# Attention value transposes batched two blocks per PSUM bank, with the attention step timetable shifted

A Trainium2 kernel in Tile, reviewed for correctness before it was run.

## The reference

~~~python
import jax, jax.numpy as jnp
from jax import lax
import numpy as np
D_MODEL = 1024
BATCH = 1
SEQ = 1024
DEPTH = 1
EPS = 1e-6
GMLP_WIDTH = 768
GMLP_GROUPS = 4
GMLP_GROUP_DIM = GMLP_WIDTH // GMLP_GROUPS
GMLP_CHUNK = 128
HEAD_DIM = 64
HEADS_PER_GROUP = 4
DILATED_GROUPS = ((128, 1), (512, 4), (2048, 16))
N_ATTN_GROUPS = 3
N_ATTN_HEADS = N_ATTN_GROUPS * HEADS_PER_GROUP
ATTN_WIDTH = N_ATTN_HEADS * HEAD_DIM
ATTN_OUT_WIDTH = HEADS_PER_GROUP * HEAD_DIM
ATTN_BLOCK = 128
ROPE_THETA = 500000.0
ROT_DIM = HEAD_DIM // 4
N_BRANCHES = 2
IN_WIDTH = 2 * GMLP_WIDTH + 3 * ATTN_WIDTH + N_BRANCHES * D_MODEL
D_FF = 2816
CONV_WIDTH = 3
kernel_name = "hybrid_gmlp_dilated_attn_convffn"
def rms_norm(x, g):
    xf = x.astype(jnp.float32)
    y = xf * lax.rsqrt(jnp.mean(xf * xf, axis=-1, keepdims=True) + EPS)
    return (y * g.astype(jnp.float32)).astype(x.dtype)
def apply_partial_rope(t, cos, sin):
    half = ROT_DIM // 2
    rot = t[..., :ROT_DIM].astype(jnp.float32)
    t1, t2 = rot[..., :half], rot[..., half:]
    rotated = jnp.concatenate([t1 * cos - t2 * sin, t1 * sin + t2 * cos], axis=-1)
    return jnp.concatenate([rotated.astype(t.dtype), t[..., ROT_DIM:]], axis=-1)
def chunked_spatial_gating(z, norm_g, w_s, b_s):
    b, s, _ = z.shape
    u, v = z[..., :GMLP_WIDTH], z[..., GMLP_WIDTH:]
    v = rms_norm(v, norm_g)
    n_chunks = s // GMLP_CHUNK
    vg = v.reshape(b, n_chunks, GMLP_CHUNK, GMLP_GROUPS, GMLP_GROUP_DIM)
    causal = jnp.tril(jnp.ones((GMLP_CHUNK, GMLP_CHUNK), dtype=bool))
    w = jnp.where(causal[None], w_s, jnp.zeros_like(w_s))
    mixed = jnp.einsum('gts,bcsgd->bctgd', w, vg) + b_s.T[None, None, :, :, None]
    return u * mixed.reshape(b, s, GMLP_WIDTH)
def banded_window_attention(q, k, v, steps):
    n, l, h, dh = q.shape
    nb = -(-l // ATTN_BLOCK)
    pad = nb * ATTN_BLOCK - l
    def blocks(t):
        t = jnp.pad(t, ((0, 0), (0, pad), (0, 0), (0, 0)))
        return t.reshape(n, nb, ATTN_BLOCK, h, dh)
    def with_prev(t):
        prev = jnp.pad(t, ((0, 0), (1, 0), (0, 0), (0, 0), (0, 0)))[:, :-1]
        return jnp.concatenate([prev, t], axis=2)
    qb = blocks(q)
    kc = with_prev(blocks(k))
    vc = with_prev(blocks(v))
    scores = jnp.einsum('nbqhd,nbkhd->nbhqk', qb, kc,
                        preferred_element_type=jnp.float32) * (HEAD_DIM ** -0.5)
    qi = jnp.arange(ATTN_BLOCK)[:, None]
    ki = jnp.arange(2 * ATTN_BLOCK)[None, :]
    dist = ATTN_BLOCK + qi - ki
    band = (dist >= 0) & (dist <= steps)
    first_ok = (jnp.arange(nb)[:, None, None] > 0) | (ki[None] >= ATTN_BLOCK)
    valid = band[None] & first_ok
    scores = jnp.where(valid[None, :, None], scores, -jnp.inf)
    m = jnp.max(scores, axis=-1, keepdims=True)
    p = jnp.exp(scores - m)
    den = jnp.sum(p, axis=-1, keepdims=True)
    out = jnp.einsum('nbhqk,nbkhd->nbqhd', (p / den).astype(v.dtype), vc)
    lse = (m + jnp.log(den))[..., 0]
    lse = lse.transpose(0, 1, 3, 2).reshape(n, nb * ATTN_BLOCK, h)[:, :l]
    out = out.reshape(n, nb * ATTN_BLOCK, h, dh)[:, :l]
    return out, lse
def dilated_mixture_attention(q, k, v):
    b, s = q.shape[:2]
    outs, lses = [], []
    for g, (window, dil) in enumerate(DILATED_GROUPS):
        lo, hi = g * HEADS_PER_GROUP, (g + 1) * HEADS_PER_GROUP
        sub = s // dil
        def to_residue(t):
            t = t[:, :, lo:hi].reshape(b, sub, dil, HEADS_PER_GROUP, HEAD_DIM)
            return t.transpose(0, 2, 1, 3, 4).reshape(b * dil, sub, HEADS_PER_GROUP, HEAD_DIM)
        o, lse = banded_window_attention(to_residue(q), to_residue(k), to_residue(v), window // dil)
        o = o.reshape(b, dil, sub, HEADS_PER_GROUP, HEAD_DIM).transpose(0, 2, 1, 3, 4)
        lse = lse.reshape(b, dil, sub, HEADS_PER_GROUP).transpose(0, 2, 1, 3)
        outs.append(o.reshape(b, s, HEADS_PER_GROUP, HEAD_DIM))
        lses.append(lse.reshape(b, s, HEADS_PER_GROUP))
    o_all = jnp.stack(outs, axis=3)
    alpha = jax.nn.softmax(jnp.stack(lses, axis=-1), axis=-1)
    mixed = jnp.einsum('bshg,bshgd->bshd', alpha.astype(o_all.dtype), o_all)
    return mixed.reshape(b, s, ATTN_OUT_WIDTH)
def causal_depthwise_conv(a, w, bias):
    s = a.shape[1]
    a_pad = jnp.pad(a, ((0, 0), (CONV_WIDTH - 1, 0), (0, 0)))
    y = a_pad[:, 0:s] * w[0]
    for j in range(1, CONV_WIDTH):
        y = y + a_pad[:, j:j + s] * w[j]
    return y + bias
def setup_inputs(seed: int = 0) -> dict:
    key = jax.random.key(seed)
    ks = jax.random.split(key, 16)
    f32 = jnp.float32
    nrm = lambda k, shape, scale: jax.random.normal(k, shape, f32) * scale
    return {
        "x": nrm(ks[0], (BATCH, SEQ, D_MODEL), 1.0),
        "positions": jnp.broadcast_to(jnp.arange(SEQ, dtype=jnp.int32), (BATCH, SEQ)),
        "mix_norm_g": 1.0 + nrm(ks[1], (DEPTH, D_MODEL), 0.02),
        "w_in": nrm(ks[2], (DEPTH, D_MODEL, IN_WIDTH), D_MODEL ** -0.5),
        "gmlp_norm_g": 1.0 + nrm(ks[3], (DEPTH, GMLP_WIDTH), 0.02),
        "w_spatial": nrm(ks[4], (DEPTH, GMLP_GROUPS, GMLP_CHUNK, GMLP_CHUNK), GMLP_CHUNK ** -0.5),
        "b_spatial": 1.0 + nrm(ks[5], (DEPTH, GMLP_GROUPS, GMLP_CHUNK), 0.1),
        "w_branch_a": nrm(ks[6], (DEPTH, GMLP_WIDTH, D_MODEL), GMLP_WIDTH ** -0.5),
        "w_branch_b": nrm(ks[7], (DEPTH, ATTN_OUT_WIDTH, D_MODEL), ATTN_OUT_WIDTH ** -0.5),
        "w_out": nrm(ks[8], (DEPTH, D_MODEL, D_MODEL), D_MODEL ** -0.5),
        "ffn_norm_g": 1.0 + nrm(ks[9], (DEPTH, D_MODEL), 0.02),
        "w_up": nrm(ks[10], (DEPTH, D_MODEL, 2 * D_FF), D_MODEL ** -0.5),
        "conv_w": nrm(ks[11], (DEPTH, CONV_WIDTH, D_FF), CONV_WIDTH ** -0.5),
        "conv_b": nrm(ks[12], (DEPTH, D_FF), 0.01),
        "w_down": nrm(ks[13], (DEPTH, D_FF, D_MODEL), D_FF ** -0.5),
        "final_norm_g": 1.0 + nrm(ks[14], (D_MODEL,), 0.02),
    }
def reference(x, positions, mix_norm_g, w_in, gmlp_norm_g, w_spatial, b_spatial,
              w_branch_a, w_branch_b, w_out, ffn_norm_g, w_up, conv_w, conv_b,
              w_down, final_norm_g):
    b, s, _ = x.shape
    inv_freq = ROPE_THETA ** (-jnp.arange(0, ROT_DIM, 2, dtype=jnp.float32) / ROT_DIM)
    ang = positions.astype(jnp.float32)[..., None] * inv_freq
    cos = jnp.cos(ang)[:, :, None, :]
    sin = jnp.sin(ang)[:, :, None, :]
    splits = [2 * GMLP_WIDTH, 2 * GMLP_WIDTH + ATTN_WIDTH,
              2 * GMLP_WIDTH + 2 * ATTN_WIDTH, 2 * GMLP_WIDTH + 3 * ATTN_WIDTH]
    for layer in range(DEPTH):
        h = rms_norm(x, mix_norm_g[layer])
        proj = h @ w_in[layer]
        z_a, q, k, v, gate_logits = jnp.split(proj, splits, axis=-1)
        y_a = chunked_spatial_gating(jax.nn.gelu(z_a, approximate=False),
                                     gmlp_norm_g[layer], w_spatial[layer], b_spatial[layer])
        q = apply_partial_rope(q.reshape(b, s, N_ATTN_HEADS, HEAD_DIM), cos, sin)
        k = apply_partial_rope(k.reshape(b, s, N_ATTN_HEADS, HEAD_DIM), cos, sin)
        v = v.reshape(b, s, N_ATTN_HEADS, HEAD_DIM)
        y_b = dilated_mixture_attention(q, k, v)
        gates = jax.nn.sigmoid(gate_logits.reshape(b, s, N_BRANCHES, D_MODEL))
        merged = gates[:, :, 0] * (y_a @ w_branch_a[layer]) + gates[:, :, 1] * (y_b @ w_branch_b[layer])
        x = x + merged @ w_out[layer]
        h2 = rms_norm(x, ffn_norm_g[layer])
        up = h2 @ w_up[layer]
        a, val = up[..., :D_FF], up[..., D_FF:]
        a = causal_depthwise_conv(a, conv_w[layer], conv_b[layer])
        x = x + (jax.nn.gelu(a, approximate=False) * val) @ w_down[layer]
    return rms_norm(x, final_norm_g)
_drawn_inputs = setup_inputs
def setup_inputs(seed=0):
    import zlib
    import numpy as np
    out = dict(_drawn_inputs(seed))
    spreads = {}
    factors = {'mix_norm_g': 4.562,
     'gmlp_norm_g': 8.0,
     'ffn_norm_g': 11.238,
     'conv_b': 31.624,
     'final_norm_g': 8.244}
    for name, (base, spread) in spreads.items():
        noise = np.random.default_rng([zlib.crc32(name.encode()), seed]).standard_normal(out[name].shape)
        drawn = base * np.exp(spread * noise) if base else spread * noise
        out[name] = __import__('jax').numpy.asarray(drawn.astype(out[name].dtype))
    for name, factor in factors.items():
        out[name] = (out[name] * factor).astype(out[name].dtype)
    return out
~~~

## The kernel before

This version passed the check below.

Parts that the change does not touch are left out, as marked.

~~~python
from contextlib import ExitStack
from fractions import Fraction
import numpy as np
import concourse.bass as bass
import concourse.tile as tile
from concourse import mybir
from concourse._compat import with_exitstack
from concourse.masks import make_identity
F32 = mybir.dt.float32
F32R = mybir.dt.float32r
BF16 = mybir.dt.bfloat16
I32 = mybir.dt.int32
AF = mybir.ActivationFunctionType
ALU = mybir.AluOpType
PSUM = bass.MemoryType.PSUM
DRAM = bass.MemoryType.DRAM
P = 128
S = 1024
D = 1024
NB = S // P
KT = D // P
HALF = 512
GW = 768
NCT = GW // P
NH = 4
HD = 64
DFF = 2816
NFF = DFF // P
EPS = 1e-6
NEG = -1.0e30
ROT = 16
OFF_U, OFF_V, OFF_Q, OFF_K, OFF_VV, OFF_G = 0, 768, 1536, 2304, 3072, 3840
GROUPS = (1, 2, 0)
FIRST = 2
UW = NH * HD + 2 * NH
KSLOTS = 2
INV_FREQ = [float(np.float32(500000.0 ** (-i / ROT))) for i in range(0, ROT, 2)]
def inv_two_pi_parts(n):
# ... lines 39 to 43 left out
    for i in range(n):
        unit = Fraction(1, 2 ** (14 + 12 * i))
        c = (rest / unit).__floor__()
        parts.append(float(c * unit))
        rest -= c * unit
    return parts
def input_pairs():
# ... lines 51 to 55 left out
    for p in range(3):
        pairs.append(("zv", p))
        cols += run(OFF_V + 256 * p, 256)
    for g in GROUPS:
# ... lines 60 to 65 left out
    for dt in (0, 1, 2, 3, "zu", 4, 5, 6, 7):
        if dt == "zu":
            for p in range(3):
                pairs.append(("zu", p))
                cols += run(OFF_U + 256 * p, 256)
        else:
            pairs.append(("ga", dt))
            cols += run(OFF_G + P * dt, P) + run(OFF_G + D + P * dt, P)
    return pairs, cols
# ... lines 75 to 93 left out
):
# ... lines 95 to 101 left out
    const = ctx.enter_context(tc.tile_pool(name="const", bufs=1))
    small = ctx.enter_context(tc.tile_pool(name="small", bufs=4))
    r_stack, g0_stack = ExitStack(), ExitStack()
    rpool = r_stack.enter_context(tc.tile_pool(name="rpool", bufs=1, side="right"))
    g0pool = g0_stack.enter_context(
        tc.tile_pool(name="g0pool", bufs=1, side="right", reuse_waits="tile")
    )
    ps_acc = ctx.enter_context(tc.tile_pool(name="ps_acc", bufs=3, space=PSUM))
    ps_tr = ctx.enter_context(tc.tile_pool(name="ps_tr", bufs=2, space=PSUM))
    dram = ctx.enter_context(tc.tile_pool(name="dram", bufs=1, space=DRAM))
    R = rpool.tile([P, 16, 1024], F32R, name="R")
    G1 = rpool.tile([P, 8, 1024], F32R, name="G1")
    G0 = g0pool.tile([P, 8, 1024], F32R, name="G0")
    ident = const.tile([P, P], F32, name="ident")
    mhalf = const.tile([P, 1], F32, name="mhalf")
    chan = const.tile([P, 8 + NCT + 4 * NFF + KT], F32, name="chan")
    lower, upper = slice(0, HALF), slice(HALF, D)
    QK = KT // 2
    NK = NFF // 2
# ... lines 121 to 124 left out
    def acc_tile(name):
        return ps_acc.tile([P, HALF], F32, name=name, tag="acc")
    def tr_tile(name):
        return ps_tr.tile([P, HALF], F32, name=name, tag="tr")
    def f32(ap):
        return ap.bitcast(F32)
    PASSES = ((0, 0), (0, 1), (1, 0))
    HIGH_FIRST = [(w, a, kt) for w, a in ((0, 0), (1, 0), (0, 1)) for kt in range(D // P // 2)]
    waiting = []
    written = [False]
    def to_parts(hi, lo, src, lo_eng):
        nc.scalar.activation(hi, src, AF.Copy)
        fn = lambda: lo_eng.tensor_tensor(lo, src, f32(hi), ALU.subtract)
        if written[0] and lo_eng is nc.vector:
            waiting.append(fn)
        else:
            fn()
    def low(n):
        for _ in range(min(n, len(waiting))):
            waiting.pop(0)()
    def write_order():
# ... lines 146 to 148 left out
        )
        written[0] = True
        return stack
    def end_order(stack):
        low(len(waiting))
        written[0] = False
        stack.close()
    def rms_scale(name, src, width, junk):
        ms = small.tile([P, 1], F32, name=f"ms_{name}", tag="ms")
        nc.scalar.activation(junk, src, AF.Square, accum_out=ms)
        me = small.tile([P, 1], F32, name=f"me_{name}", tag="me")
        nc.gpsimd.tensor_scalar(me, ms, 1.0 / width, EPS, ALU.mult, ALU.add)
        rs = small.tile([P, 1], F32, name=f"rs_{name}", tag="rs")
        nc.gpsimd.tensor_tensor(rs, me, mhalf, ALU.pow)
        return rs
    def load_broadcast(dst, src):
        nc.sync.dma_start(dst, src.partition_broadcast(P).rearrange("q o d -> q (o d)"))
    clock = [0]
    pending = {}
    def after(lag, fn):
        pending.setdefault(clock[0] + lag, []).append(fn)
    def tick():
        clock[0] += 1
        for fn in pending.pop(clock[0], []):
            fn()
    def drain():
        while pending:
            tick()
    pe_order = ExitStack()
    pe_order.enter_context(tc.manual_schedule(engines={mybir.EngineType.PE}))
    left = {}
    def left_parts(rows_of, name, src, part):
        arena, row = rows_of[name]
# ... lines 182 to 186 left out
    PAIRS, _ = input_pairs()
    NP_IN = len(PAIRS)
    w_stack, c_in, cx_stack, x_stack = ExitStack(), ExitStack(), ExitStack(), ExitStack()
    yc = w_stack.enter_context(tc.tile_pool(name="yc", bufs=1))
    wt = w_stack.enter_context(tc.tile_pool(name="wt", bufs=5))
    cpool = c_in.enter_context(tc.tile_pool(name="cpool", bufs=1))
    cxp = cx_stack.enter_context(tc.tile_pool(name="cxp", bufs=1))
    xp = x_stack.enter_context(tc.tile_pool(name="xp", bufs=1))
    ps_d_stack = ExitStack()
    ps_d = ps_d_stack.enter_context(tc.tile_pool(name="ps_d0", bufs=3, space=PSUM))
    YC = yc.tile([P, 2, 1024], F32, name="YC")
    X = xp.tile([P, 8, 1024], F32, name="X")
    C = [cpool.tile([P, 2, 1024], F32, name=f"C{i}") for i in range(2)]
    C.append(cxp.tile([P, 2, 1024], F32, name="C2"))
    OPS_IN = 4
    IN_ROWS = {
# ... lines 203 to 207 left out
    def in_load(n, which):
        st = wt.tile([P, KT, P], F32, name=f"wr_{n}_{which}", tag="wr")
# ... lines 210 to 230 left out
    def in_sums(n, name):
        summed.add((n, name))
        weight_sums(
            raws[n, 0], raws.get((n, 1)), in_t3, n, name,
            lambda: wt.tile([P, HALF], F32, name=f"wt3_{n}", tag="t3", bufs=1), nc.vector,
        )
    def in_split(n, name):
# ... lines 238 to 242 left out
        return (
            lambda: nc.scalar.activation(op[:, 0], src, AF.Copy),
            lambda: nc.vector.tensor_tensor(op[:, 1], src, f32(op[:, 0]), ALU.subtract),
        )
# ... lines 247 to 252 left out
    ORDERED = 18
# ... lines 254 to 259 left out
    def in_ahead(i, far, look):
        while in_ready["load"] < min(i + far, len(in_order)):
            n, name = in_order[in_ready["load"]]
            if name == "P1" or name == "P6":
                in_load(n, int(name == "P6"))
            in_ready["load"] += 1
        while in_ready["op"] < min(i + look, len(in_order)):
            in_op(*in_order[in_ready["op"]])
            in_ready["op"] += 1
# ... lines 269 to 271 left out
    swap0 = wt.tile([P, S], F32, name="ones", tag="swap", bufs=1)
# ... lines 273 to 285 left out
    for k in range(QK):
        t = wt.tile([P, KT, P], F32, name=f"wr_lead_{k}", tag="wr")
# ... lines 288 to 304 left out
    nc.vector.memset(ones, 1.0)
    make_identity(nc, ident)
    warm = acc_tile("warm")
    def warm_up(n):
        for _ in range(n):
            nc.tensor.matmul(warm[:, :P], ident, ident, start=True, stop=True)
    mss, rss = {}, {}
    gate = small.tile([P, 1], F32, name="gate", tag="gate", bufs=1)
    def square_row(h, b):
        if b == 0:
            mss[h] = small.tile([P, 4], F32, name=f"ms_x{h}", tag="ms4", bufs=2)
# ... lines 316 to 318 left out
    def root(h):
        me = small.tile([P, 4], F32, name=f"me_x{h}", tag="me4", bufs=2)
        rs = rss[h] = small.tile([P, 4], F32, name=f"rs_x{h}", tag="rs4", bufs=2)
# ... lines 322 to 326 left out
    def diagonal(h):
        for b in range(4):
            dg, rs = dgs[h][:, b * P : (b + 1) * P], rss[h][:, b : b + 1]
            nc.vector.tensor_scalar(dg, ident, rs, (-1.0, 1.0)[h], ALU.mult, ALU.mult)
    def spread(h):
        bc = tr_tile(f"rs_bc{h}")
        for b in range(4):
            bs = slice(b * P, (b + 1) * P)
            nc.tensor.matmul(bc[:, bs], ones, dgs[h][:, bs], start=True, stop=True)
        return bc
    def quarter(i, j, kt):
        return X[:, j * QK + kt, (lower, upper)[i]]
    NEGATED = ("A11", "A12", "S3", "S4")
    Z = YC.rearrange("p i (a t) -> p (i a) t", a=2)
    QUARTERS = {"A11": (0, 0), "A12": (0, 1), "A22": (1, 1), "S2": (0, 0), "S3": (1, 0), "S4": (0, 1)}
    def pair_of(k, i, j):
        return X[:, j * QK + 2 * k : j * QK + 2 * k + 2, (lower, upper)[i]]
    def in_left(name, k):
# ... lines 345 to 350 left out
        if name in NEGATED:
            return (
                lambda: nc.scalar.activation(hi, src, AF.Copy, scale=-1.0),
                lambda: nc.vector.scalar_tensor_tensor(
                    lo, src, -1.0, f32(hi), ALU.mult, ALU.subtract
                ),
            )
        return (
            lambda: nc.scalar.activation(hi, src, AF.Copy),
            lambda: nc.vector.tensor_tensor(lo, src, f32(hi), ALU.subtract),
        )
# ... lines 362 to 367 left out
    U_ROWS = {(0, 0): (R, 4), (0, 1): (R, 8), (1, 0): (G1, 0), (1, 1): (G0, 4)}
    raw_x = {}
    def raw_left(h, kt, n=2):
# ... lines 371 to 376 left out
        return (
            lambda: nc.scalar.activation(hi, xs, AF.Copy),
            lambda: nc.vector.tensor_tensor(lo, xs, f32(hi), ALU.subtract),
        )
# ... lines 381 to 410 left out
    FUNC = {"zv": AF.Gelu, "zu": AF.Gelu}
    LEFT = {"P1": "A11", "P2": "A12", "P6": "S2", "P7": "S3", "P5": "S1", "P4": "A22", "P3": "S4"}
    SHARED = {"P2": "P1", "P4": "P7", "P3": "P5"}
    in_banks = {}
    held = []
    def in_product(n, name):
# ... lines 417 to 421 left out
        else:
            acc = ps_d.tile([P, HALF], F32, name=f"in_{n}_{name}", tag="dn")
        in_banks[n, name] = acc
        op = in_ops.pop((n, name))
        for i, (w, a, kt) in enumerate(HIGH_FIRST):
            nc.tensor.matmul(
                acc, op[:, w, kt, :], left[LEFT[name], kt][:, a, :],
                start=opened and i == 0,
                stop=i == len(HIGH_FIRST) - 1,
                skip_group_check=not opened,
            )
            if i % 6 == 5:
                tick()
        if (n, name) == (FIRST, "P4"):
            held.append(lambda: in_evict(n, name, acc))
        else:
            in_evict(n, name, acc)
            while held:
                held.pop()()
    def in_evict(n, name, acc):
        kind, _ = PAIRS[n]
        func = FUNC.get(kind, AF.Copy)
        src = in_turn(n, acc)
        c11, c12, c21, c22 = (c_half(n, i, h) for h in range(2) for i in range(2))
        add = nc.vector.tensor_tensor
        def final(i, h, t):
            if func != AF.Copy:
                nc.scalar.activation(t, t, func)
            in_final(n, i, h)
        if name == "P1":
            nc.scalar.activation(c12, src, AF.Copy)
        elif name == "P6":
            add(c12, c12, src, ALU.add)
# ... lines 455 to 468 left out
    LEAD_ROWS = ((G1, 4), (G0, 0))
# ... lines 470 to 473 left out
    def lead_parts(kt, cs=slice(0, HALF)):
        hi, lo, src = lead_op(kt, 0, cs), lead_op(kt, 1, cs), lead_w[kt][:, cs]
        gain = chan[:, kt : kt + 1]
        return (
            lambda: nc.scalar.activation(hi, src, AF.Copy, scale=gain),
            lambda: nc.vector.scalar_tensor_tensor(
                lo, src, gain, f32(hi), ALU.mult, ALU.subtract
            ),
        )
    def lead_pass(b, kt, p, cs=slice(0, HALF)):
        if b not in lead_banks:
            name = f"pl_{b}"
            lead_banks[b] = (
                acc_tile(name) if b in (3, 4, 5) else ps_d.tile([P, HALF], F32, name=name, tag="dn")
            )
        w, a = PASSES[p]
        h, c = divmod(b, 4)
        nc.tensor.matmul(
            lead_banks[b][:, cs], raw_x[h, kt][:, a, c * P : (c + 1) * P], lead_op(kt, w, cs),
            start=kt == 0 and p == 0 and cs.start == 0,
            stop=kt == KT - 1 and p == 2,
            skip_group_check=True,
        )
    def lead_step(blocks, kt, cs=slice(0, HALF)):
# ... lines 498 to 507 left out
    mixd = dram.tile([NCT, P, S], F32, name="mixd")
    gated = dram.tile([2, KT, P, S], F32, name="gated")
    qkd = {(g, o): dram.tile([256, S], F32, name=f"{o}d{g}") for g in GROUPS for o in "qk"}
    zv = {}
    def in_final(n, i, h):
        kind, p = PAIRS[n]
        ct = c_tile(n)
        hs = slice(h * HALF, (h + 1) * HALF)
        if kind == "zv":
            if (i, h) in ((0, 1), (1, 0)):
                for bb in range(2):
                    after(5 + bb if h else 4 + bb, lambda b=4 * h + 2 * bb: turn_v(ct, b))
            if (i, h) == (1, 0):
                for b in range(NB):
                    after(7 + 2 * b, lambda b=b: norm_v(b))
                    after(12 + 2 * b, lambda b=b: spatial(b))
        elif kind == "qa":
            if (i, h) == (1, 0):
                turned(n)
                for r, o in ((0, "q"), (64, "k")):
                    nc.sync.dma_start(qkd[p, o][64:128, :], ct[r : r + 64, 1, :])
        elif kind == "qc":
            if (i, h) == (1, 0):
                for t, o in enumerate("qk"):
                    nc.sync.dma_start(qkd[p, o][128:256, :], ct[:, t, :])
        elif kind == "v":
            if (i, h) == (1, 0):
                attention(p, ct)
        elif kind == "ga":
            nc.sync.dma_start(gated[i, p, :, hs], ct[:, i, hs])
        else:
            c = 2 * p + i
            ys = ya[:, c, hs]
            nc.vector.tensor_tensor(ys, ys, ct[:, i, hs], ALU.mult)
    def turn_v(ct, b):
        pt = tr_tile(f"vt_{b}")
        for k in range(4):
            o = (b + k // 2) * P
            nc.tensor.transpose(pt[:, k * P : (k + 1) * P], ct[:, k % 2, o : o + P], ident)
        nc.scalar.activation(
            zv["V"][:, b : b + 2], pt.rearrange("p (b c) -> p b c", b=2), AF.Copy
        )
    ms_lead = small.tile([P, NB], F32, name="ms_lead", tag="ms8", bufs=1)
# ... lines 551 to 558 left out
    def norm_v(b):
        v = zv["V"][:, b]
        ms = small.tile([P, 1], F32, name=f"ms_v{b}", tag="ms")
        nc.scalar.activation(zv["junk"], v, AF.Square, accum_out=ms)
        me = small.tile([P, 1], F32, name=f"me_v{b}", tag="me")
        nc.gpsimd.tensor_scalar(me, ms, 1.0 / GW, None, ALU.mult)
        nc.gpsimd.tensor_tensor(me, me, ms_lead[:, b : b + 1], ALU.add)
        rs = small.tile([P, 1], F32, name=f"rs_v{b}", tag="rs")
        nc.gpsimd.tensor_tensor(rs, me, mhalf, ALU.pow)
        def scale():
            for t in (lead_value(b), v):
                nc.vector.tensor_scalar(t, t, rs, None, ALU.mult)
        after(2, scale)
    def spatial(b):
        wspT, b_bc = zv["wspT"], zv["b_bc"]
# ... lines 574 to 581 left out
        for c in order:
# ... lines 583 to 586 left out
            if c % 3 == 1:
                for s in range(2):
                    hs = slice(s * 64, s * 64 + 64)
                    nc.tensor.matmul(
                        acc[hs], v[:, hs], wspT[:, (c * 2 + s) // 3, :], start=True, stop=True
                    )
            else:
                nc.tensor.matmul(acc, v, wspT[:, c * 2 // 3, :], start=True, stop=True)
        for c in order:
            v, acc = place(c)
# ... lines 597 to 605 left out
    def open_zv():
        zp = zv["pool"]
        zv["V"] = zp.tile([P, NB, 256], F32, name="V")
        zv["C"] = [zp.tile([P, 2, 1024], F32, name=f"C{i}") for i in (3, 4)]
        lent = zp.tile([P, P], F32, name="junk_v")
        zv["junk"] = lent.bitcast(BF16)
        b_bc = zv["b_bc"] = zp.tile([P, NCT, P], F32, name="b_bc")
# ... lines 613 to 618 left out
        wspT = zv["wspT"] = zp.tile([P, 4, P], F32, name="wspT")
# ... lines 620 to 630 left out
    def turned(n):
        sw = wt.tile([P, S], F32, name=f"swap_{n}", tag="swap", bufs=1)
# ... lines 633 to 635 left out
        def rope():
# ... lines 637 to 648 left out
            for r, o, d0 in ((0, "q", 0), (32, "k", 0), (64, "q", 32), (96, "k", 32)):
                nc.sync.dma_start(qkd[g, o][d0 : d0 + 32, :], t[r : r + 32])
        after(12, rope)
    scratch = {g: dram.tile([S, UW], F32, name=f"scr{g}") for g in (1, 2)}
    def scratch_rows(g, T):
# ... lines 654 to 657 left out
    class Attend:
        def __init__(self, g, T, vts):
            self.g, self.T, self.vts = g, T, vts
            self.has_prev = (g == 0 and T > 0) or (g == 1 and T % 2 == 1)
            self.slot = T % KSLOTS
# ... lines 663 to 668 left out
        def load(self):
            got = []
            for o in "qk":
                t = at.tile([P, NH, P], F32, name=f"{o}_{self.name}", tag="qk", bufs=3)
                src = qkd[self.g, o][:, self.T * P : (self.T + 1) * P]
                src = src.rearrange("(d h) t -> d h t", h=NH)
                for half in range(2):
                    nc.sync.dma_start(t[half * 64 : half * 64 + 64], src)
                got.append(t)
            self.q_raw, self.k_raw = got
        def turn(self):
            qs = self.qs = at.tile([P, NH, P], F32R, name=f"qs_{self.name}", tag="qs", bufs=1)
            nc.scalar.activation(qs, self.q_raw, AF.Copy)
            nc.vector.tensor_tensor(
                qs[64:P], self.q_raw[64:P], f32(qs[64:P]), ALU.subtract
            )
            to_parts(kring[:, self.slot, 0], kring[:, self.slot, 1], self.k_raw, nc.vector)
        def score(self):
            name = self.name
            sc = ps_x.tile([P, 2, 2, 256], F32, name=f"sc_{name}", tag="sc")
            s0, s1 = (t % KSLOTS for t in self.halves)
            for h in range(NH):
                dst = sc[:, h % 2, h // 2, :]
                if self.has_prev:
                    for part in range(2):
                        keys = kring[:, s0 : s1 + 1 : s1 - s0, part, h, :]
                        nc.tensor.matmul(
                            dst, self.qs[:, h, :], keys, start=part == 0, stop=part == 1
                        )
                else:
                    nc.tensor.matmul(dst, self.qs[:, h, :], kring[:, s0, :, h, :], start=True, stop=True)
            lo = 0 if self.has_prev else P
            st = at.tile([P, UW], F32, name=f"st_{name}", tag="st", bufs=2)
            mx = small.tile([P, NH], F32, name=f"mx_{name}", tag="mx")
            pr_t = at.tile([P, NH, 256], F32, name=f"pr_{name}", tag="pr", bufs=2)
# ... lines 704 to 735 left out
        def turn_p(self):
            pT = at.tile([P, NH * 2, P], F32, name=f"pT_{self.name}", tag="pT", bufs=1)
            for q in range(0, len(self.blocks), 4):
                pp = tr_tile(f"pp_{self.name}_{q}")
                for i, (h, s) in enumerate(self.blocks[q : q + 4]):
                    nc.tensor.transpose(
                        pp[:, i * P : (i + 1) * P], self.pr[:, h, s * P : (s + 1) * P], ident
                    )
                dst = pT[:, q : q + 4, :]
                src = pp.rearrange("p (i t) -> p i t", i=4)
                if q == 0:
                    nc.scalar.activation(dst, src, AF.Copy)
                else:
                    nc.vector.tensor_copy(dst, src)
            self.pT = pT
        def product(self):
            pu = ps_x.tile([P, 256], F32, name=f"pu_{self.name}", tag="pu")
            n = len(self.parts)
            for i, (h, s) in enumerate(self.blocks):
                vt = self.vts[self.halves[s]]
                nc.tensor.matmul(
                    pu[:, h * HD : (h + 1) * HD],
                    self.pT[:, i, :],
                    vt[:, h * HD : (h + 1) * HD],
                    start=i % n == 0,
                    stop=i % n == n - 1,
# ... lines 762 to 767 left out
        def combine(self, pu):
            T, st = self.T, self.st
            others = []
            for g in (1, 2):
                t = at.tile([P, UW], F32, name=f"ld_{g}_{T}", tag=f"ld{g}", bufs=1)
                nc.sync.dma_start(t, scratch[g][T * P : (T + 1) * P, :])
                others.append(t)
            srcs = [st] + others
            nms = [t[:, 256 : 256 + NH] for t in srcs]
            dens = [t[:, 256 + NH : 256 + 2 * NH] for t in srcs]
            w = small.tile([P, 3, NH], F32, name=f"w_{T}", tag="w", bufs=2)
            nmin = small.tile([P, NH], F32, name=f"nmin_{T}", tag="nmin", bufs=2)
            z = small.tile([P, NH], F32, name=f"z_{T}", tag="z", bufs=2)
            wd = small.tile([P, 3, NH], F32, name=f"wd_{T}", tag="wd", bufs=2)
# ... lines 782 to 799 left out
            for g in (1, 2):
                o = others[g - 1]
                nc.gpsimd.tensor_tensor(v4(o[:, 0:256]), v4(o[:, 0:256]), wb(g), ALU.mult)
                nc.gpsimd.tensor_tensor(yb, yb, o[:, 0:256], ALU.add)
            after(5, self.turn_y)
        def turn_y(self):
            pt = tr_tile(f"ybt_{self.T}")
            for c in range(2):
                nc.tensor.transpose(
                    pt[:, c * P : (c + 1) * P], self.st[:, c * P : (c + 1) * P], ident
                )
            nc.scalar.activation(
                YC[:, :, self.T * P : (self.T + 1) * P],
                pt[:, 0:256].rearrange("p (c t) -> p c t", c=2),
                AF.Copy,
            )
        def start(self, s):
            after(max(1, s - 6), self.load)
            after(s, self.turn)
            after(s + 3, self.score)
            after(s + 8, self.turn_p)
            after(s + 10, self.product)
    def attention(g, ct):
        vts = {}
        def turn_v(T):
            pt = tr_tile(f"avt_{g}_{T}")
            for i in range(2):
                nc.tensor.transpose(
                    pt[:, i * P : (i + 1) * P], ct[:, i, T * P : (T + 1) * P], ident
                )
            vts[T] = at.tile([P, 256], F32, name=f"v_{g}_{T}", tag="vt", bufs=8)
            nc.scalar.activation(vts[T], pt[:, :256], AF.Copy)
        for T in range(8):
            after(2 + T + T // 3, lambda T=T: turn_v(T))
            Attend(g, T, vts).start(4 + 5 * T)
    at = kring = mask = mask2 = None
    def open_attention():
        nonlocal at, kring, mask, mask2
        at = at_stack.enter_context(tc.tile_pool(name="at", bufs=2, reuse_waits="tile"))
        kring = at.tile([P, KSLOTS, 2, NH, P], F32R, name="kring", bufs=1)
        mask = at.tile([P, 3 * P], F32, name="mask", bufs=1)
        mask2 = at.tile([P, P], F32, name="mask2", bufs=1)
        sign = at.tile([P, 256], F32, name="sign", tag="vt", bufs=8)[0:1, 0:P]
        nc.gpsimd.memset(mask, 0.0)
        nc.gpsimd.memset(sign[:, 0::2], 1.0)
        nc.gpsimd.memset(sign[:, 1::2], -1.0)
        for m in (mask[:, 0:P], mask[:, 2 * P : 3 * P]):
            nc.gpsimd.affine_select(
                out=m, in_=m, compare_op=ALU.is_ge, fill=NEG,
                base=0, pattern=[[1, P]], channel_multiplier=-1,
            )
        def causal(m):
            nc.gpsimd.affine_select(
                out=m, in_=m, compare_op=ALU.is_ge, fill=NEG,
                base=0, pattern=[[-1, P]], channel_multiplier=1,
            )
        def parity_mask():
            pg = tr_tile("pg")
            nc.tensor.matmul(pg[:, :P], sign, sign, start=True, stop=True)
            nc.vector.tensor_scalar(mask2, pg[:, :P], 1.0, -0.5 * NEG, ALU.subtract, ALU.mult)
            causal(mask2)
        causal(mask[:, P : 2 * P])
        after(8, parity_mask)
    wsum = {n: dram.tile([NK, P, HALF], F32, name=f"w{n}") for n in ("T1", "T2", "T3", "T4")}
    wd_raw = {}
# ... lines 865 to 867 left out
    def wd_load(kt):
        if kt < NK:
            for j in range(2):
                for k in range(2):
                    t = wd.tile([P, HALF], F32, name=f"wd{j}{k}_{kt}", tag=f"wd{j}{k}")
# ... lines 873 to 895 left out
    WB_ROWS = {
# ... lines 897 to 899 left out
    def prep_b(dt):
        if dt < KT:
            his, los = [], []
            for hf in range(2):
# ... lines 904 to 911 left out
                to_parts(hi, lo, wstaged[dt][:, hf * 4 : hf * 4 + 4, :], nc.vector if dt < 2 else nc.gpsimd)
                his.append(hi)
                los.append(lo)
            wunits[dt] = (his, los)
    at_stack, zv_stack, ya_stack = ExitStack(), ExitStack(), ExitStack()
# ... lines 917 to 919 left out
    def rot_bank(name):
        if not rot_halves:
            t = ps_x.tile([P, 2, HALF], F32, name=name, tag="sc")
            rot_halves.extend((t[:, 1], t[:, 0]))
        return rot_halves.pop()
    def beginning():
        nc.scalar.dma_start(chan, per_channel)
        chain, wide, turns = rot_tables(
            nc, lent, [[YC[:, i, lower], YC[:, i, upper]] for i in range(2)],
            rot_bank, ident, pos, YC,
        )
        def some(n):
            for _ in range(min(n, len(chain))):
                chain.pop(0)()
        halves, first, then = (slice(0, 256), slice(256, HALF)), range(4), range(4, 8)
        nc.scalar.activation(gate, mhalf, AF.Gelu)
        warm_up(9)
        both(lead_parts(0, halves[0]), raw_left(0, 0, 1), lead_parts(0, halves[1]))
        for cs in halves:
            lead_step(first, 0, cs)
        for kt in range(1, QK):
            both(raw_left(0, kt, 1))
            both(lead_parts(kt))
            lead_step(first, kt)
        some(3)
        both(raw_left(0, 4), lead_parts(4))
        some(3)
        both(lead_parts(5))
        some(9)
        lead_step(first, 4)
        lead_step(first, 5)
        for b in range(4):
            square_row(0, b)
# ... lines 953 to 958 left out
        for p in range(3):
            if p == 1:
                bc0 = spread(0)
            for b in first:
                lead_pass(b, 6, p)
        h1_hi, h1_lo = raw_left(1, 0)
        h1_hi()
        for b in first:
            lead_step((b,), KT - 1)
        for b in range(3):
# ... lines 969 to 1008 left out
        s2 = left_of("S2")
        square_lead(first)
        s2[0][0]()
        lead_step(then, 6)
# ... lines 1013 to 1029 left out
        for k in range(2):
            x_sum_dma(4, k)
        return some, lambda: len(chain), wide, turns, a22, s3
    late = {}
    def split_of(n, name):
        late[n, name] = in_split(n, name)
        in_ready["op"] += 1
    def meanwhile(i):
# ... lines 1038 to 1067 left out
        elif i == 4:
# ... lines 1069 to 1077 left out
            zv["pool"] = zv_stack.enter_context(
                tc.tile_pool(name="zvp", bufs=1, reuse_waits="tile")
# ... lines 1080 to 1110 left out
    for i, (n, name) in enumerate(in_order):
# ... lines 1112 to 1124 left out
        if n == 2 and name == "P3":
            ps_d_stack.close()
            ps_x = ps_x_stack.enter_context(
                tc.tile_pool(name="ps_x", bufs=1, space=PSUM, reuse_waits="tile")
            )
        if PAIRS[n] == ("v", GROUPS[0]) and name == "P6":
            while pending:
                tick()
            zv_stack.close()
            cx_stack.close()
            open_attention()
        if PAIRS[n] == ("ga", 3) and name == "P3":
# ... lines 1137 to 1139 left out
            wd = ya_stack.enter_context(tc.tile_pool(name="wd", bufs=2, reuse_waits="tile"))
            yap = ya_stack.enter_context(tc.tile_pool(name="yap", bufs=1, reuse_waits="tile"))
            ya = yap.tile([P, NCT, S], F32, name="ya")
# ... lines 1143 to 1146 left out
        if n == NP_IN - 1 and name == "P1":
            for dt in range(2):
                wstaged[dt] = wt.tile([P, KT, P], F32, name=f"wbs_{dt}", tag="wr")
# ... lines 1150 to 1161 left out
    big = ctx.enter_context(tc.tile_pool(name="big", bufs=1, reuse_waits="tile"))
    Y = big.tile([P, 8, 1024], F32, name="Y")
    tp = b_stack.enter_context(tc.tile_pool(name="tp", bufs=4, reuse_waits="tile"))
    leadp = c_stack.enter_context(tc.tile_pool(name="leadp", bufs=1, reuse_waits="tile"))
    lead = leadp.tile([P, 3, 1024], F32R, name="lead", tag="lead")
    wp = wp_stack.enter_context(tc.tile_pool(name="wp", bufs=4, reuse_waits="tile"))
    ps_d = ctx.enter_context(tc.tile_pool(name="ps_d", bufs=3, space=PSUM, reuse_waits="tile"))
    MIX_ROWS = {
# ... lines 1170 to 1172 left out
    def stage_b(dt):
        if dt < KT:
            wstaged[dt] = wp.tile([P, 8, P], F32, name=f"wbs_{dt}", tag="wbs", bufs=2)
            load_b(dt)
    LAST_B = KT - 2
    def gate_load(dt, h):
        t = gates[dt, h] = wp.tile([P, 2, HALF], F32, name=f"g_{dt}_{h}", tag="gt", bufs=3)
# ... lines 1180 to 1188 left out
    def chan_major(acc, unit, h, kts):
        for n, kt in enumerate(kts):
            for i, (a, b) in enumerate(PASSES):
                nc.tensor.matmul(
                    acc,
                    unit[a][kt // 4][:, kt % 4, :],
                    two(R, 8 * h + kt)[:, b, :],
                    start=n == 0 and i == 0,
                    stop=n == len(kts) - 1 and i == 2,
                )
            if n % 2 == 1:
# ... lines 1200 to 1202 left out
    osum = {n: dram.tile([P, QK, HALF], F32, name=f"o{n}") for n in ("T1", "T2", "T3", "T4")}
# ... lines 1204 to 1237 left out
    OSEQ = ("P1", "P2", "P6", "P5", "P3", "P7", "P4")
    B_OF = {"P1": "B11", "P2": "B21", "P6": "T2", "P7": "T3", "P5": "T1", "P4": "T4", "P3": "B22"}
# ... lines 1240 to 1264 left out
    def merge_mm(dt, h):
        pa = acc_tile(f"pa_{dt}_{h}")
        chan_major(pa, wunits[dt], h, range(6))
        pb = ps_d.tile([P, HALF], F32, name=f"pb_{dt}_{h}", tag="dn")
# ... lines 1269 to 1302 left out
    for q in range(2):
        st = wp.tile([P, 8, P], F32, name=f"wos_{q}", tag="wbs", bufs=2)
# ... lines 1305 to 1352 left out
    wq = c_stack.enter_context(tc.tile_pool(name="wq", bufs=4, reuse_waits="tile"))
    opx = wq.tile([P, 4, 1024], F32R, name="opx", bufs=1)
    p5_high, p5_low = (
        wq.tile([P, HALF], F32R, name=f"p5_{part}", bufs=1) for part in ("high", "low")
    )
    UP_ROWS = {**MIX_ROWS, "A21": MIX_ROWS["S4"], "S1": (opx, 0)}
    x1d = dram.tile([S, D], F32, name="x1d")
    gd = dram.tile([NFF, P, S], F32, name="gd")
    gsum = {n: dram.tile([NK, P, HALF], F32, name=f"g{n}") for n in ("S1", "S2", "S3")}
    x1_t = x1d.rearrange("(b p) d -> p b d", p=P)
    def temp(name):
        return tp.tile([P, HALF], F32, name=name, tag="t")
    upst, ops, t3s = {}, {}, {}
    def up_load(ff, which):
        st = wq.tile([P, KT, P], F32, name=f"up_{which}_{ff}", tag="upst", bufs=5)
# ... lines 1368 to 1372 left out
    LEADS = (1, 2, 3)
# ... lines 1374 to 1401 left out
    def up_ahead(loads, opened):
        while ready["load"] < min(loads, len(order)):
            ff, name = order[ready["load"]]
            if name in ("P1", "P6"):
# ... lines 1406 to 1414 left out
    GAIN = 8 + NCT + 4 * NFF
# ... lines 1416 to 1434 left out
    def out_ahead(loads, opened):
        while out_done["load"] < min(loads, 14):
            q = out_done["load"]
            if q >= 2:
                st = wq.tile([P, KT, P], F32, name=f"wos_{q}", tag="upst", bufs=5)
# ... lines 1440 to 1447 left out
    def out_bank(name, blk):
# ... lines 1449 to 1452 left out
        return ps_d.tile([P, HALF], F32, name=f"wo_{name}_{blk}", tag="dn")
    sqs2 = {}
    def square_h(b, c):
        if b not in sqs2:
            sqs2[b] = small.tile([P, 2], F32, name=f"sq_{b}", tag="sq", bufs=8)
# ... lines 1458 to 1514 left out
    TURNS = {18: 0, 19: 1, 20: 2, 21: 3, 26: 4, 27: 5}
    BEFORE = {21: 2, 22: 4, 23: 4, 24: 0, 25: 0, 26: 0, 27: 0}
    AFTER = {20: 2, 24: 2, 25: 1, 26: 1}
# ... lines 1518 to 1520 left out
    for j, name in enumerate(OSEQ):
# ... lines 1522 to 1526 left out
        for n in range(4):
# ... lines 1528 to 1535 left out
            if name == "P1":
                for blk in range(3) if n == 2 else range(n, n + n // 3):
                    out_result(name, blk, accs[blk])
                if n == 3:
                    own = leadp.tile([P, 6, HALF], F32, name="own", tag="lead")
# ... lines 1541 to 1619 left out
    def keep_edge(ff, acc):
        edges[ff] = small.tile([P, 2], F32, name=f"edge_{ff}", tag="edge")
        nc.vector.tensor_copy(edges[ff], acc[:, HALF - 2 :])
    def plain_product_up(h, which, beside):
        name = f"pu_{h}_{which}"
        if h or which:
            acc = ps_d.tile([P, HALF], F32, name=name, tag="dn")
# ... lines 1627 to 1639 left out
    def up_product(ff, name, beside=None):
# ... lines 1641 to 1643 left out
        elif opened:
            acc = ps_d.tile([P, HALF], F32, name=f"u{name}_{ff}", tag="dn")
# ... lines 1646 to 1685 left out
    SEQ = ("P1", "P6", "P2", "P7", "P5", "P4", "P3")
    A_OF = {
# ... lines 1688 to 1690 left out
    SLOT_ROWS = (12, 14, 0, 2, 4, 6, 8, 10)
# ... lines 1692 to 1700 left out
    def down_load(s):
# ... lines 1702 to 1705 left out
        for n, src in [(a, left_quarter(a, kt)) for a in A_OF[SEQ[j]]] + [("b", b_src)]:
            t = dr.tile([P, HALF], F32, name=f"d{n}_{j}_{kt}", tag="raw")
# ... lines 1708 to 1847 left out
    OPEN = (0, 1, 2, 2, 2, 3, 4)
    for i, (ff, name) in enumerate(order):
        if i < 23:
            continue
        if i <= last_p2:
            up_ahead(i + 9, i + 4)
            if written[0] and name in ("P2", "P4"):
                made = len(waiting)
                up_product(ff, name, lambda: up_ahead(i + 9, i + 5))
                low(made)
            else:
                up_product(ff, name)
                low(len(waiting))
            if i == last_p2:
                end_order(last_b)
        else:
            if i == last_p2 + 1:
                last_u = write_order()
            made = len(waiting)
            ahead = lambda: (up_ahead(i + 9, i + 4), down_ahead(2 * (i - last_p2 + 1), OPEN[i - last_p2 - 1]))
            if name == "P4":
# ... lines 1869 to 1875 left out
        if i == last_p2:
            g0_stack.close()
            dr = dr_stack.enter_context(
                tc.tile_pool(name="dr", bufs=16, side="right", reuse_waits="tile")
            )
            down_ahead(2, 0)
    def down_bank(j, blk):
# ... lines 1883 to 1887 left out
        return ps_d.tile([P, HALF], F32, name=name, tag="dn")
    CONTINUES = {"P2": "P1", "P4": "P7", "P3": "P5"}
# ... lines 1890 to 1900 left out
    def load_residual():
# ... lines 1902 to 1905 left out
        for blk in range(4):
            x22[blk] = dp.tile([P, HALF], F32, name=f"x22_{blk}", bufs=1)
            nc.sync.dma_start(x22[blk], x1_t[:, 4 + blk, upper])
    def square(b, c):
        if b not in sqs:
            sqs[b] = small.tile([P, 3], F32, name=f"fsq_{b}", tag="fsq", bufs=8)
        cs = (lower, upper)[c]
        jk = dp.tile([P, HALF], F32, name=f"fj_{b}_{c}", tag="fj")
# ... lines 1914 to 1930 left out
    def last_blocks(acc):
# ... lines 1932 to 1935 left out
        for i, cs in enumerate(quarter):
# ... lines 1937 to 1939 left out
            jk = dp.tile([P, HALF], F32, name=f"fj_{b}_{1 + i}", tag="fj")
# ... lines 1941 to 1983 left out
    for j, name in enumerate(SEQ):
# ... lines 1985 to 1990 left out
        for kt in range(together):
            made = len(waiting)
            down_ahead(s + 8, s + 5)
            low(made)
            if s == 3:
# ... lines 1996 to 1999 left out
                dp = ctx.enter_context(tc.tile_pool(name="dp", bufs=2, reuse_waits="tile"))
                final_bc = dp.tile([P, D], F32, name="final_bc", bufs=1)
# ... lines 2002 to 2020 left out
def finish_rms(nc, small, mhalf, sq, name, *last):
    me = small.tile([P, 3], F32, name=f"fm_{name}", tag="me")
# ... lines 2023 to 2028 left out
    rs = small.tile([P, 1], F32, name=f"fr_{name}", tag="rs")
    nc.gpsimd.tensor_tensor(rs, before, mhalf, ALU.pow)
    return rs
def rot_tables(nc, lent, wides, bank, ident, pos, out):
    NF = ROT // 2
    W = NB * NF
# ... lines 2035 to 2115 left out
_INS = [
# ... lines 2117 to 2119 left out
_OUTS = [((1, 1024, 1024), "float32")]
def kernel(**inputs):
# ... lines 2122 to 2126 left out
    for name in _INS:
        a = np.ascontiguousarray(laid[name])
        arrays[f"in_{name}_dram"] = a
        args.append(
            nc.dram_tensor(
# ... lines 2132 to 2134 left out
    for i, (shape, dtype) in enumerate(_OUTS):
        dt = mybir.dt.from_np(np.dtype(dtype))
        args.append(nc.dram_tensor(f"out_{i}_dram", shape, dt, kind="ExternalOutput").ap())
# ... lines 2138 to 2142 left out
~~~

## The change

The value blocks of each attention group are transposed two at a time: four 128x128 transposes fill one PSUM bank and a single ScalarE copy evacuates both blocks, halving the number of evacuations. The value tiles become four tiles of two blocks instead of eight tiles of one, in the same SBUF space. The transposes come a few ticks later and run first in their tick. The probability-value product moves from `s + 10` to `s + 13`, so that the tensor engine finds the transposed probabilities ready.

~~~diff
--- before.py
+++ after.py
@@ -164,10 +164,11 @@
     def load_broadcast(dst, src):
         nc.sync.dma_start(dst, src.partition_broadcast(P).rearrange("q o d -> q (o d)"))
     clock = [0]
     pending = {}
-    def after(lag, fn):
-        pending.setdefault(clock[0] + lag, []).append(fn)
+    def after(lag, fn, first=False):
+        due = pending.setdefault(clock[0] + lag, [])
+        due.insert(0 if first else len(due), fn)
     def tick():
         clock[0] += 1
         for fn in pending.pop(clock[0], []):
             fn()
@@ -817,30 +818,31 @@
             after(max(1, s - 6), self.load)
             after(s, self.turn)
             after(s + 3, self.score)
             after(s + 8, self.turn_p)
-            after(s + 10, self.product)
+            after(s + 13, self.product)
     def attention(g, ct):
         vts = {}
         def turn_v(T):
             pt = tr_tile(f"avt_{g}_{T}")
-            for i in range(2):
-                nc.tensor.transpose(
-                    pt[:, i * P : (i + 1) * P], ct[:, i, T * P : (T + 1) * P], ident
-                )
-            vts[T] = at.tile([P, 256], F32, name=f"v_{g}_{T}", tag="vt", bufs=8)
-            nc.scalar.activation(vts[T], pt[:, :256], AF.Copy)
+            for k in range(4):
+                o = (T + k // 2) * P
+                nc.tensor.transpose(pt[:, k * P : (k + 1) * P], ct[:, k % 2, o : o + P], ident)
+            vt = at.tile([P, 2, 256], F32, name=f"v_{g}_{T}", tag="vt", bufs=4)
+            nc.scalar.activation(vt, pt.rearrange("p (t c) -> p t c", t=2), AF.Copy)
+            vts[T], vts[T + 1] = vt[:, 0], vt[:, 1]
+        for T, lag in zip(range(0, 8, 2), (5, 7, 10, 12)):
+            after(lag, lambda T=T: turn_v(T), first=True)
         for T in range(8):
-            after(2 + T + T // 3, lambda T=T: turn_v(T))
             Attend(g, T, vts).start(4 + 5 * T)
     at = kring = mask = mask2 = None
     def open_attention():
         nonlocal at, kring, mask, mask2
         at = at_stack.enter_context(tc.tile_pool(name="at", bufs=2, reuse_waits="tile"))
         kring = at.tile([P, KSLOTS, 2, NH, P], F32R, name="kring", bufs=1)
         mask = at.tile([P, 3 * P], F32, name="mask", bufs=1)
         mask2 = at.tile([P, P], F32, name="mask2", bufs=1)
-        sign = at.tile([P, 256], F32, name="sign", tag="vt", bufs=8)[0:1, 0:P]
+        sign = at.tile([P, 2, 256], F32, name="sign", tag="vt", bufs=4)[0:1, 0, 0:P]
         nc.gpsimd.memset(mask, 0.0)
         nc.gpsimd.memset(sign[:, 0::2], 1.0)
         nc.gpsimd.memset(sign[:, 1::2], -1.0)
         for m in (mask[:, 0:P], mask[:, 2 * P : 3 * P]):
~~~

## The check

The check is the build for the chip, then a run in the instruction-level simulator with its race detector on. The run must end, and the outputs must be finite and agree with the reference within bounds. The ways it can end:

A. it passes
B. a data race: two accesses to the same memory (SBUF, PSUM or DRAM) that nothing orders, a PSUM bank conflict among them
C. a semaphore race: a wait that different increments can meet, or an increment or clear that is not ordered with a wait and can change what the wait sees
D. deadlock or hang: instructions wait on each other for ever, whether the build finds the cycle, the simulator stops, or the run times out
E. NaN or inf turns up in an output or on the way
F. wrong values: finite, but they differ from the reference by more than the check allows
G. a read of memory that was never written or still holds another tile's data, or an access out of bounds
H. the build refuses the kernel: no space, an operand or instruction that the hardware rules do not allow, or a check of the builder such as low-precision accumulation
I. the chip stops the program with an error

## The review, before the run

The tensor engine runs in code order (`tc.manual_schedule(engines={mybir.EngineType.PE})`). The main risk is therefore a slot whose release needs a PE instruction placed after one that waits for the slot.

**Batched transposes.** `pt` holds four 128-column blocks of fp32. That is 512 columns, exactly one 2 KiB bank by the Trainium skill's "PSUM — Partial Sum Buffer". Block k is (T + k//2, ct half k%2), which matches `"p (t c) -> p t c", t=2`, and the existing zv `turn_v` uses the same layout. `vt[:, 0]` and `vt[:, 1]` are [P, 256], as `product` expects. Safe.

**Source `ct`.** A product has 12 matmuls and so 2 ticks, and a pair has 14. `attention` is called at the end of P3. The last transpose comes at lag 12, inside the next pair. With two C tiles left, the first overwrite follows at about lag 16, and it is traced later. Safe.

**`vt` slots.** Four slots of two blocks occupy 8 KiB, as before. If each group has three pairs (qa, qc, v), groups are 42 ticks apart. The next group's value tiles come at 47, 49, 52 and 54 on the old group's clock. The old pairs are last read by products at about 22–27, 32–37, 42–47 and 52, so one slot is always free in time. `sign` is dead after `parity_mask`, before the fourth value tile needs its slot. Safe.

**`pT`, one slot.** At tick 17+5T the list holds product(T), turn_p(T+1), score(T+2), in the order in which `start` appended them. The old `pT` is read before the new one is written. Safe.

**`kring`, `qs`, `sc`, `pr`, `pu`.** Their first writes and last reads keep an order that PE can execute. `pu` is reused 5 ticks later.

**End of the attention pool.** The last `turn_y` moves from lag 54 to 57, past the P3 step of ("ga", 3). The omitted lines there must drain `pending`, as the v/P6 block does with `while pending: tick()`. This is probable.

**`st`, two slots: the place that deserves least trust.** `st` is allocated in `score` with `tag="st", bufs=2`. In groups 1 and 2 its last use is in `product`. In group 0 it lives until `turn_y`, which transposes `self.st[:, c * P : (c + 1) * P]` on PE. `combine` queues that with `after(5, self.turn_y)`, and `combine(pu)` appears to be called directly from `product`.

- Before: product(T) at 14+5T, turn_y(T) at 19+5T, turn_p(T+2) at 22+5T. PE reached turn_y(T) three ticks earlier, so st(T) was released and st(T+2) could be written.
- After: product(T) at 17+5T, turn_y(T) at 22+5T, turn_p(T+2) at 4+5(T+2)+8 = 22+5T. They share a tick.

Within that tick, turn_p(T+2) was appended when `attention` was called. turn_y(T) is appended only when product(T) runs, without `first=True`, so it goes last. PE order becomes product(T+1), turn_p(T+2), score(T+3), turn_y(T).

turn_p(T+2) transposes `self.pr`. The softmax in `score` keeps its negated maximum in `st[:, 256:260]` and its denominator in `st[:, 260:264]`. These are the fields `combine` reads as `nms` and `dens`. If, as is natural, the exp takes its bias from the first or its `accum_out` goes to the second, pr(T+2) cannot exist until st(T+2) has a slot. Both slots belong to st(T) and st(T+1). st(T) is freed only by turn_y(T), which stands behind turn_p(T+2) on PE.

For T = 0 in group 0, turn_p(2) and turn_y(0) both fall at lag 22. turn_p(2) waits for pr(2), pr(2) for st(2), st(2) for turn_y(0), and turn_y(0) for turn_p(2). That is a cycle, and the slot allocator would report it at build time. Groups 1 and 2 escape, because product(T) precedes turn_p(T+2) by 5 ticks.

The remaining doubt is the omitted softmax body. If neither `st` field were written before or by the exp, the cycle would not close.

**Numerics.** The arithmetic is unchanged.

A 0.13, B 0.01, C 0.01, D 0.79, E 0.01, F 0.01, G 0.02, H 0.02, I 0.00

Forecast: D

## The result

The version deadlocked.

~~~text
DeadlockException: Deadlock detected!
Tile qs_0_4_3449 (needed by I-3450, InstActivation from kernel.py::682) is waiting for a slot of tag 'qs' of pool 'at' (bufs=1); all of that tag's slots are held by qs_0_3_3326.
Tile st_0_2_3292 (needed by I-3299, InstTensorScalarPtr from kernel.py::730) is waiting for a slot of tag 'st' of pool 'at' (bufs=2); all of that tag's slots are held by st_0_0_3066, st_0_1_3169.
Tile wt3_15_3819 (needed by I-3820, InstTensorTensor from kernel.py::217) is waiting for a slot of tag 't3' of pool 'wt' (bufs=1); all of that tag's slots are held by wt3_14_3456.
Tile k_0_5_3440 (needed by I-3441, InstDMACopy from kernel.py::677) is waiting for a slot of tag 'qk' of pool 'at' (bufs=3); all of that tag's slots are held by k_0_4_3313, q_0_4_3310, q_0_5_3437.
Tile ld_1_3_3620 (needed by I-3621, InstDMACopy from kernel.py::774) is waiting for a slot of tag 'ld1' of pool 'at' (bufs=1); all of that tag's slots are held by ld_1_2_3495.
Tile ld_2_3_3622 (needed by I-3623, InstDMACopy from kernel.py::774) is waiting for a slot of tag 'ld2' of pool 'at' (bufs=1); all of that tag's slots are held by ld_2_2_3497.
Tile wr_16_1_3935 (needed by I-3936, InstDMACopy from kernel.py::211) is waiting for a slot of tag 'wr' of pool 'wt' (bufs=5); all of that tag's slots are held by wr_14_0_3183, wr_14_1_3212, wr_15_0_3476, wr_15_1_3573, wr_16_0_3844.
If the tiles on a line above must be live at the same time, raise bufs= for their tag or give some of them another tag.
  line 2140, in kernel: with tile.TileContext(nc) as tc:
~~~

## The repair

A later version passed the same check. Against the failing version:

~~~diff
--- before.py
+++ after.py
@@ -796,19 +796,19 @@
                 return ap.rearrange("p (h d) -> p h d", h=NH)
             def wb(g):
                 return w[:, g, :].unsqueeze(2).to_broadcast([P, NH, HD])
             yb = st[:, 0:256]
             nc.vector.tensor_tensor(v4(yb), v4(pu), wb(0), ALU.mult)
             for g in (1, 2):
                 o = others[g - 1]
                 nc.gpsimd.tensor_tensor(v4(o[:, 0:256]), v4(o[:, 0:256]), wb(g), ALU.mult)
                 nc.gpsimd.tensor_tensor(yb, yb, o[:, 0:256], ALU.add)
-            after(5, self.turn_y)
+            after(5, self.turn_y, first=True)
         def turn_y(self):
             pt = tr_tile(f"ybt_{self.T}")
             for c in range(2):
                 nc.tensor.transpose(
                     pt[:, c * P : (c + 1) * P], self.st[:, c * P : (c + 1) * P], ident
                 )
             nc.scalar.activation(
                 YC[:, :, self.T * P : (self.T + 1) * P],
                 pt[:, 0:256].rearrange("p (c t) -> p c t", c=2),
~~~

## Why

**The fault.** Two lines meet. The change moves the product with `after(s + 13, self.product)`, and the untouched `combine` still queues its transpose with `after(5, self.turn_y)`. Together they put `turn_y(T)` in the same tick as `turn_p(T+2)`, and behind it.

With `start(4 + 5 * T)`, product(T) runs at 17+5T and turn_y(T) at 22+5T. turn_p(T+2) runs at 4+5(T+2)+8 = 22+5T. Before the change, turn_y(T) stood at 19+5T, three ticks earlier.

**Code order in group 0.**
- Tick 17: product(0), turn_p(1), score(2). `score(2)` creates the third `st` tile, and product(0) queues turn_y(0).
- Tick 22: product(1), turn_p(2), score(3), turn_y(0). The first three were appended when `attention` was called. turn_y(0) was appended at tick 17 and so comes last.
- Tick 24: turn(4).

The PE keeps this order because of `tc.manual_schedule(engines={mybir.EngineType.PE})`.

**The cycle.** `st` has two slots (`tag="st", bufs=2`). The message shows `st_0_2` waiting for one while `st_0_0` and `st_0_1` hold both. `st_0_0` is last read by turn_y(0), a PE transpose of `self.st`. On the PE that transpose stands behind turn_p(2), which transposes `self.pr` of block 2. By inference, since the softmax lines are left out, `pr(2)` depends on a write into `st_0_2`. So turn_p(2) waits for `st_0_2`, `st_0_2` waits for turn_y(0), and turn_y(0) waits its turn behind turn_p(2).

In the passing version `st_0_2` may also have waited for turn_y(0). The PE reached turn_y(0) at tick 19, though, before anything that needed `pr(2)`.

**The other lines of the message.** `qs_0_4` waits for `qs_0_3`, whose last readers are the matmuls of score(3), also stuck behind turn_p(2). `k_0_5` needs one of three `qk` slots, two of which turn(4) would free. `ld_1_3` and `ld_2_3` wait for tiles that combine(2) reads, and combine(2) needs `st_0_2`. The `wt3` and `wr` lines fit weight preparation backing up behind a stopped PE. That is inferred, since those lines are left out.

**The repair.** Its one changed line, `after(5, self.turn_y, first=True)`, makes `due.insert(0, fn)` place turn_y(0) ahead of product(1), turn_p(2) and score(3). `st_0_0` is then released before the PE reaches an instruction that needs `st_0_2`. This removes the cycle itself. It neither enlarges a pool nor avoids a check.

The repair keeps `s + 13`, the four-transpose bank, the two-block `vt` tiles, the `sign` tile and `first=True` on `turn_v`. None of these is wrong by itself, and `s + 13` did harm only through the order within the tick.

Other likely cures, not run: a product lag of 12, which puts turn_y(T) at 21+5T, or `bufs=3` for `st` if space allows.

**Not settled.** How `pr(2)` depends on `st_0_2` is in left-out lines. The message gives only a first write by an `InstTensorScalarPtr` at line 730. That some PE instruction ahead of turn_y(0) in tick 22 needs `st_0_2` follows from the deadlock and from the reordering that cures it. That this instruction is turn_p(2) is inferred. The direct call of `combine` from `product` is also left out. The cure supports it: a later call would put turn_y(0) in a later tick, where being first would not move it ahead of turn_p(2).

## On a chip

The build stops with the exception, so no program reaches a chip. If this PE order were emitted with the same waits, the engines would wait on each other for ever: the Trainium skill's "Debugging Trainium Hangs" names an unsatisfiable set of dependencies as a cause of a kernel hang. That it would happen here is inferred from the code and was not run.

## The review in hindsight

The review forecast D and named the tile that the tool reported, with a tick and a cycle that fit the message and the repair. The deciding step was to work out the new ticks for both functions and then ask for the order inside one tick: "turn_y(T) is appended only when product(T) runs, without `first=True`, so it goes last." It then set this beside the two `st` slots and the fixed PE order, and counted T = 0 in group 0 at lag 22. The message agrees: `st_0_2` waits while `st_0_0` and `st_0_1` hold the slots.

It marked two links as unseen: that `combine` "appears to be called directly from `product`", and that the softmax writes `st` before or by the exp. The repair supports the first. The run supports a dependence of the second kind without showing which instruction carries it.

The places it closed, namely the `vt` slots, the source `ct` and `pT`, and the drain at the end of the pool, which it called probable, stayed unchanged in the version that passed. No real flaw appears.

## What to carry to other kernels

When a step of a software timetable moves, recompute every step queued relative to it, including those queued from inside it, and look for new ties in one tick. In a tie, on an engine that runs in code order, the list order becomes the engine's order, and a callback appended late stands behind those already in the list. For each tile with few slots, find the instruction that frees the oldest slot. Where both are on one engine with a fixed order and all of that tag's other slots stay held, it must stand before the first instruction that depends on the tile waiting for that slot.
